# Latent attention with rotary keys, gated depthwise convolution and final normalisation

A Trainium2 kernel in Tile, and a series of changes to it. Each change is traced through the code, then its result is given.

The kernel projects a 1024 × 1024 activation into latent queries, latent keys and values, rotary parts and gates, runs eight causal attention heads, and then applies a gated depthwise convolution block with layer normalisation and a final norm. The operands of the large fp32 products are split into a high and a low F32R part, and `mm3` accumulates three products in PSUM; the Scalar engine evacuates and applies table functions while Vector and GpSimd do the elementwise work. The first stage keeps its scratch in pool `ar`, its scaled input in `ax` and its PSUM tiles in `pa`; all three are closed before the attention pools open, and query rotary, gate and attention results pass through DRAM tiles. Every SBUF and PSUM buffer is a tile of some tag, with a number of slots set by its call or its pool: a tile takes its slot at its first write and gives it up after its last reader. The framework derives the semaphores between engines and DMA queues from those reads and writes.

## The inputs

The reference program's inputs, by name, type and shape:

~~~text
x: float32 [1, 1024, 1024]
positions: int32 [1, 1024]
final_norm_g: float32 [1024]
mla_norm_g: float32 [1, 1024]
mla_w_in: float32 [1, 1024, 1728]
mla_q_norm_g: float32 [1, 384]
mla_w_qb: float32 [1, 384, 1536]
mla_kv_norm_g: float32 [1, 256]
mla_w_kvb: float32 [1, 256, 2048]
mla_w_out: float32 [1, 1024, 1024]
conv_norm_g: float32 [1, 1024]
conv_w_in: float32 [1, 1024, 3072]
conv_b_in: float32 [1, 3072]
conv_dw_w: float32 [1, 31, 1024]
conv_dw_b: float32 [1, 1024]
conv_ln_g: float32 [1, 1024]
conv_ln_b: float32 [1, 1024]
conv_w_out: float32 [1, 1024, 1024]
conv_b_out: float32 [1, 1024]
~~~

## The kernel

This version passes the check below.

~~~python
import math
from contextlib import ExitStack
import concourse.bass as bass
import concourse.tile as tile
from concourse import mybir
from concourse.masks import make_identity
from concourse._compat import with_exitstack
F32 = mybir.dt.float32
F32R = mybir.dt.float32r
BF16 = mybir.dt.bfloat16
I32 = mybir.dt.int32
AF = mybir.ActivationFunctionType
ALU = mybir.AluOpType
AX = mybir.AxisListType
PSUM = bass.MemoryType.PSUM
P = 128
T = 1024
D = 1024
KD = D // P
NH = 8
CK = 31
NTAP = 16
CH = 512
HC = CH // 2
NQL = 3
NKV = 2
QSCALE = 1.0 / math.sqrt(192.0)
_COLS = {}
_NC = 0
for _name, _n in (
    ("g0", 8), ("gq", 3), ("gkv", 2), ("g1", 8), ("ba", 8), ("bb", 8), ("bg", 8),
    ("dwb", 8), ("lng", 8), ("lnb", 8), ("bout", 8), ("gf", 8),
    ("dwe", 8 * NTAP), ("dwo", 8 * NTAP), ("freq", 1), ("sgn", 1), ("halfpi", 1),
):
    _COLS[_name] = _NC
    _NC += _n
_TWO_PI = 2.0 * math.pi
def _short_parts():
    parts, rest = [], _TWO_PI
    for ulp in (2.0 ** -9, 2.0 ** -21, 2.0 ** -33):
        q = math.floor(rest / ulp) * ulp
        parts.append(q)
        rest -= q
    parts.append(rest)
    return parts
_PI_PARTS = _short_parts()
@with_exitstack
def hybrid_body(ctx, tc, xT, xP, pos, cols, w1a, w1b, wqr, wqk, wv, wo, wc, we, out):
    nc = tc.nc
    v, s, g, pe, sp = nc.vector, nc.scalar, nc.gpsimd, nc.tensor, nc.sync
    const = ctx.enter_context(tc.tile_pool(name="const", bufs=1))
    wp = ctx.enter_context(tc.tile_pool(name="wp", bufs=2))
    col = const.tile([P, _NC], F32, name="col")
    sp.dma_start(col, cols)
    def cc(name, i=0):
        k = _COLS[name] + i
        return col[:, k : k + 1]
    ident = const.tile([P, P], F32, name="ident")
    make_identity(nc, ident)
    ones = const.tile([P, P], F32, name="ones")
    g.memset(ones, 1.0)
    small = ctx.enter_context(tc.tile_pool(name="small", bufs=1))
    ngsum = const.tile([P, 8 * NTAP], F32, name="ngsum")
    dwb2 = const.tile([P, 8], F32, name="dwb2")
    ropeS = [[tc.dram_tile([P, T], F32, name=f"ropeS{k}{p_}") for p_ in range(2)]
             for k in range(4)]
    gateS = [tc.dram_tile([P, T], F32, name=f"gateS{h}") for h in range(NH)]
    ogS = [[tc.dram_tile([P, CH], F32, name=f"ogS{h}{c}") for c in range(2)] for h in range(NH)]
    def load_w(src, n, nm, alloc=None):
        if alloc is None:
            def alloc(name):
                return wp.tile([P, 1024], F32R, tag="w", bufs=5, name=name)
        raw = wp.tile([P, 1024], F32, tag="wraw", name=f"wr_{nm}")
        sp.dma_start(raw[:, :n], src)
        hi = alloc(f"wh_{nm}")
        s.activation(hi[:, :n], raw[:, :n], AF.Copy)
        lo = alloc(f"wl_{nm}")
        g.tensor_tensor(lo[:, :n], raw[:, :n], hi[:, :n].bitcast(F32), ALU.subtract)
        return hi, lo
    def mm3(ps, wh, wl, xh, xl, start, stop):
        pe.matmul(ps, wh, xh, start=start, stop=False)
        pe.matmul(ps, wh, xl, start=False, stop=False)
        pe.matmul(ps, wl, xh, start=False, stop=stop)
    def inv_sqrt(srcs, ntok, inv_n, eps, alloc, nm, extra=None):
        nt = ntok // P
        ps = alloc(f"cs{nm}")
        for t_ in range(nt):
            for i, src in enumerate(srcs):
                pe.matmul(ps[:, t_ : t_ + 1], src[:, sl(t_)], ones[:, 0:1],
                          start=(i == 0), stop=(i == len(srcs) - 1))
        ms = small.tile([P, 8], F32, tag="ms", bufs=3, name=f"ms{nm}")[:, :nt]
        rt = small.tile([P, 8], F32, tag="rt", bufs=4, name=f"rt{nm}")[:, :nt]
        sq = small.tile([P, 8], F32, tag="sq", bufs=2, name=f"sq{nm}")[:, :nt]
        if extra is None:
            v.tensor_scalar(ms, ps[:, :nt], inv_n, eps, ALU.mult, ALU.add)
        else:
            v.tensor_tensor(ms, ps[:, :nt], extra, ALU.mult)
            v.tensor_tensor(ms, ms, extra, ALU.mult)
            v.tensor_scalar(ms, ms, inv_n, eps, ALU.mult, ALU.add)
        s.activation(sq, ms, AF.Sqrt)
        v.reciprocal(rt, sq)
        v.tensor_tensor(sq, rt, rt, ALU.mult)
        v.scalar_tensor_tensor(sq, ms, -0.5, sq, ALU.mult, ALU.mult)
        v.scalar_tensor_tensor(rt, sq, 1.5, rt, ALU.add, ALU.mult)
        return rt
    def spread(rt, ntok, alloc, nm):
        ps = alloc(f"bc{nm}")
        for t_ in range(ntok // P):
            pe.matmul(ps[:, sl(t_)], rt[:, t_ : t_ + 1].to_broadcast([P, P]), ident,
                      start=True, stop=True)
        return ps
    def halves(ap):
        return ap.rearrange("p (b n) -> p b n", b=2)
    def sl(k, n=P):
        return slice(k * n, (k + 1) * n)
    es_mid = ExitStack()
    long = ctx.enter_context(tc.tile_pool(name="long", bufs=8))
    def long_tile(shape, dtype, nm):
        return long.tile(shape, dtype, tag="long", name=nm)
    midk = es_mid.enter_context(tc.tile_pool(name="midk", bufs=1, reuse_waits="tile"))
    krh = midk.tile([P, T], F32R, name="krh")
    krl = midk.tile([P, T], F32R, name="krl")
    qnh = [long_tile([P, T], F32R, f"qnh{i}") for i in range(NQL)]
    qnl = [long_tile([P, T], F32R, f"qnl{i}") for i in range(NQL)]
    kvh = [long_tile([P, T], F32R, f"kvh{i}") for i in range(NKV)]
    kvl = [midk.tile([P, T], F32R, name=f"kvl{i}") for i in range(NKV)]
    es_ar = ExitStack()
    ar = es_ar.enter_context(tc.tile_pool(name="ar", bufs=1, reuse_waits="tile"))
    es_ax = ExitStack()
    ax = es_ax.enter_context(tc.tile_pool(name="ax", bufs=1, side="right", reuse_waits="tile"))
    es_ap = ExitStack()
    pa = es_ap.enter_context(tc.tile_pool(name="pa", bufs=1, space=PSUM, reuse_waits="tile"))
    def tmp(nm):
        return ar.tile([P, T], F32, tag="tmp", bufs=4, name=nm)
    xgh = [ax.tile([P, T], F32R, name=f"xgh{k}") for k in range(KD)]
    xgl = [ax.tile([P, T], F32R, name=f"xgl{k}") for k in range(KD)]
    def pacc(nm):
        return pa.tile([P, CH], F32, tag="acc", bufs=6, name=nm)
    def pstat(nm):
        return pa.tile([P, CH], F32, tag="stat", bufs=2, name=nm)
    acc3 = [[pacc(f"acc3_{m}{c}") for c in range(2)] for m in range(3)]
    ssum = ar.tile([P, T], F32, name="ssum")
    for k in range(KD):
        xs = ax.tile([P, T], F32, tag="xs", bufs=2, name=f"xs{k}")
        wh, wl = None, None
        for c in range(2):
            sp.dma_start(xs[:, sl(c, CH)], xT[sl(k), sl(c, CH)])
            if c == 0:
                wh, wl = load_w(w1a[k], 384, f"a{k}")
        for c in range(2):
            ch = sl(c, CH)
            s.activation(xgh[k][:, ch], xs[:, ch], AF.Copy, scale=cc("g0", k))
            v.scalar_tensor_tensor(
                xgl[k][:, ch], xs[:, ch], cc("g0", k), xgh[k][:, ch].bitcast(F32),
                ALU.mult, ALU.subtract)
            for m in range(3):
                mm3(acc3[m][c], wh[:, sl(m)], wl[:, sl(m)], xgh[k][:, ch], xgl[k][:, ch],
                    k == 0, k == KD - 1)
        if k == 0:
            s.activation(ssum, xs, AF.Square)
        else:
            sq = tmp(f"sq{k}")
            s.activation(sq, xs, AF.Square)
            g.tensor_tensor(ssum, sq, ssum, ALU.add)
    cosT = ar.tile([P, T], F32, name="cosT")
    sinT = ar.tile([P, T], F32, name="sinT")
    MAGIC = 1.5 * 2.0 ** 23
    BIG = MAGIC * 4096.0
    LIM = 3.1415925
    p1, p2, p3, p4 = _PI_PARTS
    for c in range(2):
        ch = sl(c, CH)
        def ttile(nm):
            return ar.tile([P, CH], F32, tag=f"trig_{nm}", name=f"trig_{nm}{c}")
        ang, nn, nh = ttile("ang"), ttile("nn"), ttile("nh")
        sp.dma_start(nn.bitcast(I32), pos[ch].partition_broadcast(P))
        v.tensor_copy(ang, nn.bitcast(I32))
        v.tensor_scalar(ang, ang, cc("freq"), None, ALU.mult)
        v.tensor_scalar(nn, ang, 1.0 / _TWO_PI, None, ALU.mult)
        v.tensor_scalar(nn, nn, MAGIC, None, ALU.add)
        v.tensor_scalar(nn, nn, -MAGIC, None, ALU.add)
        v.tensor_scalar(nh, nn, BIG, None, ALU.add)
        v.tensor_scalar(nh, nh, -BIG, None, ALU.add)
        v.tensor_tensor(nn, nn, nh, ALU.subtract)
        for part in (p1, p2, p3, p4):
            for t_ in (nh, nn):
                v.scalar_tensor_tensor(ang, t_, -part, ang, ALU.mult, ALU.add)
        v.tensor_scalar(nn, ang, 1.0 / _TWO_PI, None, ALU.mult)
        v.tensor_scalar(nn, nn, MAGIC, None, ALU.add)
        v.tensor_scalar(nn, nn, -MAGIC, None, ALU.add)
        v.scalar_tensor_tensor(ang, nn, -p1, ang, ALU.mult, ALU.add)
        v.scalar_tensor_tensor(ang, nn, -(p2 + p3 + p4), ang, ALU.mult, ALU.add)
        v.tensor_scalar(ang, ang, LIM, -LIM, ALU.min, ALU.max)
        s.activation(nh, ang, AF.Abs)
        s.activation(sinT[:, ch], ang, AF.Sin)
        s.activation(cosT[:, ch], nh, AF.Sin, bias=cc("halfpi"), scale=-1.0)
    def spread_sb(dst, rt, nm):
        for c in range(2):
            ps = spread(rt[:, 4 * c : 4 * c + 4], CH, pstat, f"{nm}{c}")
            s.activation(dst[:, sl(c, CH)], ps, AF.Copy)
    def lat_norm(zg, zs, n, gname, dh, dl, nm):
        Fc = inv_sqrt([zs], T, 1.0 / (n * P), 1e-6, pstat, nm, extra=Rc)
        Fr = small.tile([P, 8], F32, tag="Fr", bufs=2, name=f"Fr{nm}")
        v.tensor_tensor(Fr, Fc, Rc, ALU.mult)
        F = tmp(f"F{nm}")
        spread_sb(F, Fr, nm)
        for i in range(n):
            v.scalar_tensor_tensor(zg[i], zg[i], cc(gname, i), F, ALU.mult, ALU.mult)
            s.activation(dh[i], zg[i], AF.Copy)
            g.tensor_tensor(dl[i], zg[i], dh[i].bitcast(F32), ALU.subtract)
    def lat_evac(ps, zg, zs, i, nm):
        for c in range(2):
            s.activation(zg[i][:, sl(c, CH)], ps[c], AF.Copy)
        if i == 0:
            s.activation(zs, zg[i], AF.Square)
        else:
            sq = tmp(f"zsq{nm}{i}")
            s.activation(sq, zg[i], AF.Square)
            g.tensor_tensor(zs, sq, zs, ALU.add)
    def in_tile(n):
        wh, wl = load_w(w1b[n], 1024, f"b{n}")
        ps = []
        for c in range(2):
            ch = sl(c, CH)
            ps.append(pacc(f"ps_b{n}{c}"))
            for k in range(KD):
                mm3(ps[c], wh[:, sl(k)], wl[:, sl(k)], xgh[k][:, ch], xgl[k][:, ch],
                    k == 0, k == KD - 1)
        return ps
    def ztiles(n, nm):
        return [ar.tile([P, T], F32, tag="zg", bufs=3, name=f"zg{nm}{i}") for i in range(n)]
    zgkv = ztiles(NKV, "kv")
    zskv = tmp("zskv")
    for i in range(NKV):
        lat_evac(acc3[i], zgkv, zskv, i, "kv")
    kp = ar.tile([P, T], F32, tag="zg", bufs=3, name="kp")
    for c in range(2):
        s.activation(kp[:, sl(c, CH)], acc3[2][c], AF.Copy)
    ps_q0 = in_tile(0)
    R = ar.tile([P, T], F32, name="R")
    Rc = inv_sqrt([ssum], T, 1.0 / D, 1e-6, pstat, "R")
    spread_sb(R, Rc, "R")
    v.tensor_tensor(kp, kp, R, ALU.mult)
    lat_norm(zgkv, zskv, NKV, "gkv", kvh, kvl, "kv")
    kp2 = ar.tile([P, T], F32, tag="zg", bufs=3, name="kp2")
    for a in range(4):
        b = a ^ 1
        sp.dma_start(kp2[32 * a : 32 * a + 32, :], kp[32 * b : 32 * b + 32, :])
    v.tensor_tensor(kp, kp, cosT, ALU.mult)
    v.scalar_tensor_tensor(kp2, kp2, cc("sgn"), sinT, ALU.mult, ALU.mult)
    v.tensor_tensor(kp, kp, kp2, ALU.add)
    s.activation(krh, kp, AF.Copy)
    v.tensor_tensor(krl, kp, krh.bitcast(F32), ALU.subtract)
    def gate_tile(h):
        ps = in_tile(NQL + h)
        gt = tmp(f"gt{h}")
        for c in range(2):
            v.tensor_tensor(gt[:, sl(c, CH)], ps[c], R[:, sl(c, CH)], ALU.mult)
        s.activation(gt, gt, AF.Silu)
        sp.dma_start(gateS[h], gt)
    zgq = ztiles(NQL, "q")
    zsq_ = tmp("zsq_")
    for i in range(NQL):
        ps = in_tile(i) if i else ps_q0
        lat_evac(ps, zgq, zsq_, i, "q")
    lat_norm(zgq, zsq_, NQL, "gq", qnh, qnl, "q")
    def rope_pair(pr):
        ab = []
        for j in range(2):
            wh, wl = load_w(wqr[2 * pr + j], 384, f"qr{pr}{j}")
            t_ = ar.tile([P, T], F32, tag="zg", bufs=3, name=f"qr{pr}{j}")
            for c in range(2):
                ch = sl(c, CH)
                ps = pacc(f"ps_qr{pr}{j}{c}")
                for k in range(NQL):
                    mm3(ps, wh[:, sl(k)], wl[:, sl(k)], qnh[k][:, ch], qnl[k][:, ch],
                        k == 0, k == NQL - 1)
                s.activation(t_[:, ch], ps, AF.Copy, scale=QSCALE)
            ab.append(t_)
        A, B = ab
        for j in range(2):
            t1, t2 = tmp(f"rt1{pr}{j}"), tmp(f"rt2{pr}{j}")
            v.tensor_tensor(t1, A if j == 0 else B, cosT, ALU.mult)
            g.tensor_tensor(t2, B if j == 0 else A, sinT, ALU.mult)
            v.tensor_tensor(t1, t1, t2, ALU.subtract if j == 0 else ALU.add)
            hi = ar.tile([P, T], F32R, tag="rhi", bufs=1, name=f"rh{pr}{j}")
            s.activation(hi, t1, AF.Copy)
            v.tensor_tensor(t2, t1, hi.bitcast(F32), ALU.subtract)
            sp.dma_start(ropeS[j][pr], hi.bitcast(F32))
            sp.dma_start(ropeS[2 + j][pr], t2)
    for h in range(6):
        gate_tile(h)
    rope_pair(0)
    rope_pair(1)
    gate_tile(6)
    gate_tile(7)
    es_ap.close()
    es_ax.close()
    es_ar.close()
    es_b = ExitStack()
    b2 = es_b.enter_context(tc.tile_pool(name="b2", bufs=2, side="right", reuse_waits="tile"))
    b1 = es_b.enter_context(tc.tile_pool(name="b1", bufs=1, reuse_waits="tile"))
    psS_p = es_b.enter_context(tc.tile_pool(name="psS", bufs=2, space=PSUM, reuse_waits="tile"))
    psT_p = es_b.enter_context(tc.tile_pool(name="psT", bufs=2, space=PSUM, reuse_waits="tile"))
    psA_p = es_b.enter_context(tc.tile_pool(name="psA", bufs=2, space=PSUM, reuse_waits="tile"))
    identb = b1.tile([P, P], BF16, name="identb")
    v.tensor_copy(identb, ident)
    maskb = b1.tile([P, P], BF16, name="maskb")
    g.memset(maskb, 0.0)
    g.affine_select(
        out=maskb, in_=maskb, compare_op=ALU.is_ge, fill=-1e30,
        base=0, pattern=[[-1, P]], channel_multiplier=1,
    )
    heads = {}
    vpair = {}
    def proj(h):
        rq = b2.tile([P, T], F32R, tag="rq", name=f"rq{h}")
        for kind in range(4):
            sp.dma_start(rq[32 * kind : 32 * kind + 32, :].bitcast(F32),
                         ropeS[kind][h // 4][32 * (h % 4) : 32 * (h % 4) + 32, :])
        gt = b2.tile([P, T], F32, tag="gate", name=f"gateB{h}")
        sp.dma_start(gt, gateS[h])
        wh, wl = load_w(wqk[h], 640, f"qk{h}")
        q_h = b2.tile([P, T], F32R, tag="qh", name=f"qh{h}")
        q_l = b2.tile([P, T], F32R, tag="ql", name=f"ql{h}")
        k_h = b2.tile([P, T], F32R, tag="kh", name=f"kh{h}")
        k_l = b2.tile([P, T], F32R, tag="kl", name=f"kl{h}")
        for dst_h, dst_l, sh_, sl_, n, off, scale in (
            (q_h, q_l, qnh, qnl, NQL, 0, QSCALE),
            (k_h, k_l, kvh, kvl, NKV, NQL, 1.0),
        ):
            for c in range(2):
                ch = sl(c, CH)
                ps = psA_p.tile([P, CH], F32, tag="acc", name=f"pj{h}{off}{c}")
                for k in range(n):
                    mm3(ps, wh[:, sl(off + k)], wl[:, sl(off + k)], sh_[k][:, ch], sl_[k][:, ch],
                        k == 0, k == n - 1)
                s.activation(dst_h[:, ch], ps, AF.Copy, scale=scale)
                v.scalar_tensor_tensor(dst_l[:, ch], ps, scale, dst_h[:, ch].bitcast(F32),
                                       ALU.mult, ALU.subtract)
        if h % 2 == 0:
            wh, wl = load_w(wv[h // 2], 512, f"v{h}")
            vh = b2.tile([P, KD, 256], F32R, tag="vh", name=f"vh{h}")
            vl = b2.tile([P, KD, 256], F32R, tag="vl", name=f"vl{h}")
            for t2 in range(KD // 2):
                ps = psA_p.tile([P, CH], F32, tag="acc", name=f"pv{h}{t2}")
                for a in range(2):
                    tk = sl(2 * t2 + a)
                    for k in range(NKV):
                        pa_ = ps[:, sl(a, 256)]
                        w_h, w_l = wh[:, sl(k, 256)], wl[:, sl(k, 256)]
                        pe.matmul(pa_, kvh[k][:, tk], w_h, start=(k == 0), stop=False)
                        pe.matmul(pa_, kvl[k][:, tk], w_h, start=False, stop=False)
                        pe.matmul(pa_, kvh[k][:, tk], w_l, start=False, stop=(k == NKV - 1))
                dh = vh[:, 2 * t2 : 2 * t2 + 2, :].rearrange("p a b -> p (a b)")
                dl = vl[:, 2 * t2 : 2 * t2 + 2, :].rearrange("p a b -> p (a b)")
                s.activation(dh, ps, AF.Copy)
                v.tensor_tensor(dl, ps, dh.bitcast(F32), ALU.subtract)
            vpair[h // 2] = (vh, vl)
        heads[h] = (q_h, q_l, k_h, k_l, rq, gt)
    probs = {}
    def score(h, i):
        q_h, q_l, k_h, k_l, rq, _ = heads[h]
        nk = (i + 1) * P
        ps = psS_p.tile([P, T], F32, tag="S", name=f"S{h}_{i}")
        if i == 0:
            chunks, off = [(0, 256)], 0
        elif i == 4:
            chunks, off = [(0, 384), (384, 640)], 128
        else:
            chunks, off = [(a, min(a + CH, nk)) for a in range(0, nk, CH)], 0
        qs = sl(i)
        for a, b in chunks:
            o_ = ps[:, off + a : off + b]
            ks = slice(a, b)
            diag = a <= i * P < b
            pe.matmul(o_, q_h[:, qs], k_h[:, ks], start=True, stop=False)
            pe.matmul(o_, q_h[:, qs], k_l[:, ks], start=False, stop=False)
            if diag:
                pe.matmul(ps[:, off + i * P : off + nk], identb, maskb, start=False, stop=False)
            pe.matmul(o_, q_l[:, qs], k_h[:, ks], start=False, stop=False)
            pe.matmul(o_, rq[:, qs], krh[:, ks], start=False, stop=False)
            pe.matmul(o_, rq[:, qs], krl[:, ks], start=False, stop=True)
        st = b1.tile([P, 3], F32, tag="st", bufs=8, name=f"st{h}_{i}")
        v.tensor_reduce(st[:, 0:1], ps[:, off : off + nk], AX.X, ALU.max, negate=True)
        pr = b1.tile([P, T], F32, tag="P", bufs=6, name=f"P{h}_{i}")
        s.activation(pr[:, :nk], ps[:, off : off + nk], AF.Exp, bias=st[:, 0:1],
                     accum_out=st[:, 1:2])
        v.reciprocal(st[:, 2:3], st[:, 1:2])
        g.tensor_scalar(pr[:, :nk], pr[:, :nk], st[:, 2:3], 1.0, ALU.mult, ALU.mult)
        probs[h, i] = pr
    def attend(h, c):
        vh, vl = vpair[h // 2]
        vs = sl(h % 2)
        gt = heads[h][5]
        po = psA_p.tile([P, CH], F32, tag="acc", name=f"po{h}{c}")
        nj = 4 * (c + 1)
        for j in range(nj):
            il0 = max(0, j - 4 * c)
            pt = psT_p.tile([P, CH], F32, tag="T", name=f"T{h}{c}{j}")
            for il in range(il0, 4):
                pe.transpose(pt[:, sl(il)], probs[h, 4 * c + il][:, sl(j)], ident)
            hi = b1.tile([P, CH], F32R, tag="pth", bufs=4, name=f"pth{h}{c}{j}")
            lo = b1.tile([P, CH], F32R, tag="ptl", bufs=4, name=f"ptl{h}{c}{j}")
            n0 = il0 * P
            m0 = n0
            if il0 == 3:
                m0 = 2 * P
                g.memset(hi[:, m0:n0].bitcast(F32), 0.0)
                g.memset(lo[:, m0:n0].bitcast(F32), 0.0)
            s.activation(hi[:, n0:], pt[:, n0:], AF.Copy)
            v.tensor_tensor(lo[:, n0:], pt[:, n0:], hi[:, n0:].bitcast(F32), ALU.subtract)
            mm3(po[:, m0:], vh[:, j, vs], vl[:, j, vs], hi[:, m0:], lo[:, m0:],
                j == 0, j == nj - 1)
        og = b1.tile([P, CH], F32, tag="og", bufs=2, name=f"og{h}{c}")
        v.tensor_tensor(halves(og), po.rearrange("p (n b) -> p b n", b=2),
                        gt[:, sl(c, CH)].rearrange("p (n b) -> p b n", b=2), ALU.mult)
        (g if (h, c) == (NH - 1, 1) else sp).dma_start(ogS[h][c], og)
    proj(0)
    pending = None
    for h in range(NH):
        for i in range(8):
            score(h, i)
            if i == 1 and pending is not None:
                attend(*pending)
                pending = None
            if i == 3 and h + 1 < NH:
                proj(h + 1)
            if i == 5:
                attend(h, 0)
        pending = (h, 1)
    attend(*pending)
    es_b.close()
    es_mid.close()
    act = ctx.enter_context(tc.tile_pool(name="act", bufs=8, reuse_waits="tile"))
    keep = ctx.enter_context(tc.tile_pool(name="keep", bufs=1, reuse_waits="tile"))
    pc = ctx.enter_context(tc.tile_pool(name="pc", bufs=5, space=PSUM, reuse_waits="tile"))
    pcv = ctx.enter_context(tc.tile_pool(name="pcv", bufs=1, space=PSUM, reuse_waits="tile"))
    x1 = [[keep.tile([P, CH], F32, name=f"x1_{c}{m}") for m in range(KD)] for c in range(2)]
    LP = NTAP
    mix = ctx.enter_context(tc.tile_pool(name="mix", bufs=8, reuse_waits="tile"))
    def mix_tile(shape, dtype, nm):
        return mix.tile(shape, dtype, tag="mix", name=nm)
    def act_tile(grp, nm):
        if grp == "A":
            both = long_tile([P, 2, CH], F32R, f"a_{nm}")
        elif grp == "B":
            both = mix_tile([P, 2, CH], F32R, f"a_{nm}")
        else:
            both = act.tile([P, 2, CH], F32R, tag="act", name=f"a_{nm}")
        return both[:, 0, :], both[:, 1, :]
    def gemm_step(ps, wh, wl, xs_, k, cols=slice(None)):
        mm3(ps, wh[:, sl(k)], wl[:, sl(k)], xs_[k][0][:, cols], xs_[k][1][:, cols],
            k == 0, k == KD - 1)
    def gemm(ps, wh, wl, xs_, mid=None, cols=slice(None)):
        for k in range(KD):
            gemm_step(ps, wh, wl, xs_, k, cols)
            if k == KD // 2 - 1 and mid is not None:
                mid()
    def acc_tile(nm):
        return pc.tile([P, CH], F32, tag="acc", name=nm)
    def stat_tile(nm):
        return pcv.tile([P, CH], F32, tag="av", bufs=2, name=nm)
    v.scalar_tensor_tensor(ngsum, col[:, _COLS["dwe"] : _COLS["dwe"] + 8 * NTAP], -1.0,
                           col[:, _COLS["dwo"] : _COLS["dwo"] + 8 * NTAP],
                           ALU.mult, ALU.subtract)
    v.tensor_scalar(dwb2, col[:, _COLS["dwb"] : _COLS["dwb"] + 8], -2.0, None, ALU.mult)
    dpool = ctx.enter_context(tc.tile_pool(name="dpool", bufs=1, reuse_waits="tile"))
    lsum0 = dpool.tile([P, CH], F32, name="lsum0")
    def conv_tile(nm):
        return dpool.tile([P, 2, CH], F32, tag="dcv", bufs=KD, name=nm)
    es_d = ExitStack()
    dp = es_d.enter_context(tc.tile_pool(name="dp", bufs=2, reuse_waits="tile"))
    def pk_tile(nm):
        return dp.tile([P, CH], F32, tag="pk", bufs=3, name=nm)
    es_c = ExitStack()
    cp = es_c.enter_context(tc.tile_pool(name="cp", bufs=2, reuse_waits="tile"))
    h2 = {}
    ogt = {}
    for c in range(2):
        ogt[c] = []
        for h in range(NH):
            hi, lo = act_tile("AB"[c], f"og{c}{h}")
            raw = lo.bitcast(F32)
            sp.dma_start(raw, ogS[h][c])
            s.activation(hi, raw, AF.Copy)
            v.tensor_tensor(lo, raw, hi.bitcast(F32), ALU.subtract)
            ogt[c].append((hi, lo))
    ctx.enter_context(tc.manual_schedule(engines={mybir.EngineType.PE}))
    c_sq = {}
    c_rt = {}
    def o_tile(c, m, mid=None):
        ch = sl(c, CH)
        wh, wl = load_w(wo[m], 1024, f"o{c}{m}")
        xr = conv_tile(f"xr{c}{m}")[:, 0, :]
        sp.dma_start(xr, xP[sl(m), ch])
        ps = acc_tile(f"o{c}{m}")
        gemm(ps, wh, wl, ogt[c], mid)
        v.tensor_tensor(x1[c][m], ps, xr, ALU.add)
        if m == 0:
            sq_sum = cp.tile([P, CH], F32, tag="sqs", bufs=2, name=f"sqs{c}")
            s.activation(sq_sum, x1[c][m], AF.Square)
            c_sq[c] = [sq_sum, None]
        else:
            sq = pk_tile(f"csq{c}{m}")
            s.activation(sq, x1[c][m], AF.Square)
            if m < KD - 1:
                v.tensor_tensor(c_sq[c][0], c_sq[c][0], sq, ALU.add)
            c_sq[c][1] = sq
    def o_stats(c):
        c_rt[c] = inv_sqrt(c_sq[c], CH, 1.0 / D, 1e-6, stat_tile, f"c{c}")
    def o_norm(c):
        rb = spread(c_rt[c], CH, stat_tile, f"c{c}")
        h2[c] = []
        for m in range(KD):
            hi, lo = act_tile("CA"[c], f"h2{c}{m}")
            ht = conv_tile(f"ht{c}{m}")[:, 0, :]
            v.scalar_tensor_tensor(ht, x1[c][m], cc("g1", m), rb, ALU.mult, ALU.mult)
            s.activation(hi, ht, AF.Copy)
            (g if c == 1 and m % 3 else v).tensor_tensor(lo, ht, hi.bitcast(F32), ALU.subtract)
            h2[c].append((hi, lo))
    for m in range(KD):
        o_tile(0, m)
    o_tile(1, 0, mid=lambda: o_stats(0))
    o_norm(0)
    for m in range(1, KD):
        o_tile(1, m)
    dcv = []
    def load_ab(ct):
        return load_w(wc[8 + ct], 1024, f"cb{ct}"), load_w(wc[ct], 1024, f"ca{ct}")
    wab = load_ab(0)
    for ct in range(KD):
        u = mix_tile([P, 2, LP + CH], F32, f"u{ct}")
        g.memset(u[:, :, :LP], 0.0)
        (wbh, wbl), (wah, wal) = wab
        def u_part(c):
            return u[:, :, LP + c * HC : LP + (c + 1) * HC]
        def end_b(c, psb):
            s.activation(u_part(c), halves(psb), AF.Sigmoid, bias=cc("bb", ct))
        def end_a(c, psa):
            v.scalar_tensor_tensor(u_part(c), halves(psa), cc("ba", ct), u_part(c),
                                   ALU.add, ALU.mult)
        def half_b(c, mid=None):
            psb = acc_tile(f"cb{ct}{c}")
            gemm(psb, wbh, wbl, h2[c], mid)
            end_b(c, psb)
        def half_a(c):
            psa = acc_tile(f"ca{ct}{c}")
            gemm(psa, wah, wal, h2[c])
            end_a(c, psa)
        def tap(tile_or_name, i):
            if isinstance(tile_or_name, str):
                return cc(tile_or_name, ct * NTAP + i)
            return tile_or_name[:, ct * NTAP + i : ct * NTAP + i + 1]
        d_ = conv_tile(f"dcv{ct}")
        dcv.append(d_)
        su = dp.tile([P, LP + CH], F32, tag="su", bufs=1, name=f"su{ct}")
        av = pcv.tile([P, CH], F32, tag="av", bufs=2, name=f"av{ct}")
        cv = pcv.tile([P, CH], F32, tag="cv", name=f"cv{ct}")
        edge = small.tile([P, 1], F32, tag="edge", name=f"edge{ct}")
        def conv(n0, n1):
            def lag(src, i):
                return src[:, LP - i + n0 : LP - i + n1]
            E, O = u[:, 0, :], u[:, 1, :]
            a_, c_, bo, ev = av[:, n0:n1], cv[:, n0:n1], d_[:, 1, n0:n1], d_[:, 0, n0:n1]
            s.activation(bo, lag(O, 0), AF.Copy, scale=tap("dwo", 0))
            for i in range(1, NTAP - 1):
                pk = pk_tile(f"pk{ct}_{n0}_{i}")[:, : n1 - n0]
                s.activation(pk, lag(O, i), AF.Copy, scale=tap("dwo", i))
                g.tensor_tensor(bo, bo, pk, ALU.add)
            s0 = LP + n0 if n0 else 0
            v.tensor_tensor(su[:, s0 : LP + n1], E[:, s0 : LP + n1], O[:, s0 : LP + n1], ALU.add)
            s.activation(a_, lag(E, 0), AF.Identity, bias=cc("dwb", ct), scale=tap("dwe", 0))
            s.activation(c_, lag(su, 0), AF.Identity, bias=dwb2[:, ct : ct + 1],
                         scale=tap(ngsum, 0))
            for i in range(1, NTAP):
                v.scalar_tensor_tensor(a_, lag(E, i), tap("dwe", i), a_, ALU.mult, ALU.add)
            for i in range(1, NTAP - 1):
                v.scalar_tensor_tensor(c_, lag(su, i), tap(ngsum, i), c_, ALU.mult, ALU.add)
            if n0 == 0:
                v.tensor_copy(ev[:, 0:1], a_[:, 0:1])
            else:
                v.tensor_tensor(ev[:, 0:1], a_[:, 0:1], edge, ALU.add)
            v.tensor_tensor(ev[:, 1:], a_[:, 1:], bo[:, :-1], ALU.add)
            if n1 < CH:
                v.tensor_copy(edge, bo[:, -1:])
            v.tensor_tensor(bo, a_, bo, ALU.add)
            v.scalar_tensor_tensor(bo, lag(su, NTAP - 1), tap("dwe", NTAP - 1), bo,
                                   ALU.mult, ALU.subtract)
            v.tensor_tensor(bo, bo, c_, ALU.subtract)
        if ct == 0:
            half_b(0, mid=lambda: o_stats(1))
            o_norm(1)
            half_a(0)
            es_c.close()
            conv(0, HC)
            half_b(1)
            half_a(1)
            wab = load_ab(1)
            conv(HC, CH)
        else:
            half_b(0)
            half_b(1)
            half_a(0)
            half_a(1)
            if ct + 1 < KD:
                wab = load_ab(ct + 1)
            conv(0, CH)
        d0 = dcv[ct][:, :, :HC]
        if ct == 1:
            v.tensor_tensor(halves(lsum0), dcv[0][:, :, :HC], d0, ALU.add)
        elif ct > 1:
            v.tensor_tensor(halves(lsum0), halves(lsum0), d0, ALU.add)
    es_d.close()
    ep = ctx.enter_context(tc.tile_pool(name="ep", bufs=1, reuse_waits="tile"))
    y = {}
    sgs = {}
    ln_t = {}
    ln_rt = {}
    def ln_part(c, m):
        return dcv[m][:, :, c * HC : (c + 1) * HC]
    def gate_tile2(m, mid=None):
        wh, wl = load_w(wc[16 + m], 1024, f"cg{m}")
        sg2 = mix_tile([P, 2, CH], F32, f"sgt{m}")
        for c in range(2):
            ps = acc_tile(f"cg{c}{m}")
            gemm(ps, wh, wl, h2[c], mid if c == 0 else None)
            sg = sg2[:, c, :]
            s.activation(sg, ps, AF.Silu, bias=cc("bg", m))
            sgs[c, m] = sg
    def ln_mean(c):
        if c == 0:
            t_ = lsum0
        else:
            t_ = ep.tile([P, CH], F32, tag="lns", bufs=2, name="lns1")
            v.tensor_tensor(halves(t_), ln_part(c, 0), ln_part(c, 1), ALU.add)
            for m in range(2, KD):
                v.tensor_tensor(halves(t_), halves(t_), ln_part(c, m), ALU.add)
        ps = stat_tile(f"lnm{c}")
        pe.matmul(ps, ones, t_, start=True, stop=True)
        mu = ep.tile([P, CH], F32, tag="mu", bufs=2, name=f"mu{c}")
        s.activation(mu, ps, AF.Copy, scale=1.0 / D)
        for m in range(KD):
            d_ = ln_part(c, m)
            (g if m % 3 == 2 else v).tensor_tensor(d_, d_, halves(mu), ALU.subtract)
            if m == 0:
                s.activation(halves(t_), d_, AF.Square)
            else:
                sq = ep.tile([P, CH], F32, tag="sq", bufs=2, name=f"lsq{c}{m}")
                s.activation(halves(sq), d_, AF.Square)
                v.tensor_tensor(t_, t_, sq, ALU.add)
        ln_t[c] = t_
    def ln_stats(c):
        ln_rt[c] = inv_sqrt([ln_t[c]], CH, 1.0 / D, 1e-5, stat_tile, f"l{c}")
    def ln_spread(c):
        return spread(ln_rt[c], CH, stat_tile, f"l{c}")
    def ln_apply(c, rb):
        y[c] = []
        for m in range(KD):
            d_ = ln_part(c, m)
            v.tensor_tensor(d_, d_, halves(rb), ALU.mult)
            s.activation(d_, d_, AF.Silu, bias=cc("lnb", m), scale=cc("lng", m))
            v.tensor_tensor(d_, d_, halves(sgs[c, m]), ALU.mult)
            hi, lo = act_tile("CA"[c], f"y{c}{m}")
            s.activation(halves(hi), d_, AF.Copy)
            (v if m % 2 else g).tensor_tensor(halves(lo), d_, halves(hi.bitcast(F32)),
                                              ALU.subtract)
            y[c].append((hi, lo))
    for m in range(5):
        gate_tile2(m)
    ln_mean(0)
    gate_tile2(5)
    ln_mean(1)
    gate_tile2(6, mid=lambda: ln_stats(0))
    rb0 = ln_spread(0)
    gate_tile2(7, mid=lambda: ln_stats(1))
    ln_apply(0, rb0)
    kept = {}
    def e_weights(part, m):
        if m in kept:
            return kept[m]
        if part == 0 and m < 5:
            return load_w(we[m], 1024, f"e{part}{m}")
        if part == 0 or m == 0:
            def alloc(nm):
                return mix_tile([P, 1024], F32R, nm)
        else:
            def alloc(nm):
                return act.tile([P, 1024], F32R, tag="act", name=nm)
        kept[m] = load_w(we[m], 1024, f"e{part}{m}", alloc)
        return kept[m]
    e_sq = {}
    e_rt = {}
    e_gx = {}
    PARTS = [(0, 0, CH), (1, 0, HC), (1, HC, CH)]
    def e_tile(part, m, order, mid=None):
        c, n0, n1 = PARTS[part]
        w_ = n1 - n0
        wh, wl = e_weights(part, m)
        ps = acc_tile(f"e{part}{m}")[:, :w_]
        gemm(ps, wh, wl, y[c], mid, cols=slice(n0, n1))
        x_ = x1[c][m][:, n0:n1]
        v.scalar_tensor_tensor(x_, ps, cc("bout", m), x_, ALU.add, ALU.add)
        if m == order[0]:
            sq_sum = ep.tile([P, CH], F32, tag="lns", bufs=2, name=f"fsqs{part}")[:, :w_]
            s.activation(sq_sum, x_, AF.Square)
            e_sq[part] = [sq_sum, None]
        else:
            sq = ep.tile([P, CH], F32, tag="sq", bufs=2, name=f"fsq{part}{m}")[:, :w_]
            s.activation(sq, x_, AF.Square)
            if m != order[-1]:
                v.tensor_tensor(e_sq[part][0], e_sq[part][0], sq, ALU.add)
            e_sq[part][1] = sq
    def e_stats(part):
        _, n0, n1 = PARTS[part]
        e_rt[part] = inv_sqrt(e_sq[part], n1 - n0, 1.0 / D, 1e-6, stat_tile, f"e{part}")
    def e_out(part):
        c, n0, n1 = PARTS[part]
        rb = spread(e_rt[part], n1 - n0, stat_tile, f"e{part}")[:, : n1 - n0]
        for m in range(KD):
            x_ = x1[c][m][:, n0:n1]
            v.scalar_tensor_tensor(x_, x_, cc("gf", m), rb, ALU.mult, ALU.mult)
            sp.dma_start(out[sl(m), c * CH + n0 : c * CH + n1], x_)
    order = list(range(KD))
    for m in order:
        e_tile(0, m, order)
        if m == 0:
            ln_apply(1, ln_spread(1))
    order = [5, 6, 7, 0, 1, 2, 3, 4]
    for part in (1, 2):
        for i, m in enumerate(order):
            e_tile(part, m, order, mid=(lambda: e_stats(part - 1)) if i == 1 else None)
            if i == 2:
                e_out(part - 1)
    e_stats(2)
    e_out(2)
_ORDER = ["xT", "xP", "pos", "cols", "w1a", "w1b", "wqr", "wqk", "wv", "wo", "wc", "we"]
def _layout(inp):
    import numpy as np
    f = {k: np.asarray(a) for k, a in inp.items()}
    d = {}
    d["xT"] = f["x"][0].T
    d["xP"] = d["xT"].reshape(D, 2, HC, 2).transpose(0, 1, 3, 2).reshape(D, T)
    d["pos"] = f["positions"][0]
    def mt(w):
        K, M = w.shape
        return w.reshape(K // P, P, M // P, P).transpose(2, 1, 0, 3).reshape(M // P, P, K)
    cols = np.zeros((P, _NC), np.float32)
    def put(name, vec):
        n = vec.size // P
        cols[:, _COLS[name] : _COLS[name] + n] = vec.reshape(n, P).T
    put("g0", f["mla_norm_g"][0])
    put("gq", f["mla_q_norm_g"][0])
    put("gkv", f["mla_kv_norm_g"][0])
    put("g1", f["conv_norm_g"][0])
    b_in = f["conv_b_in"][0]
    put("ba", b_in[:D])
    put("bb", b_in[D : 2 * D])
    put("bg", b_in[2 * D :])
    put("dwb", f["conv_dw_b"][0])
    put("lng", f["conv_ln_g"][0])
    put("lnb", f["conv_ln_b"][0])
    put("bout", f["conv_b_out"][0])
    put("gf", f["final_norm_g"])
    dw = f["conv_dw_w"][0][::-1].reshape(CK, 8, P).transpose(2, 1, 0)
    for name, first in (("dwe", 0), ("dwo", 1)):
        taps = dw[:, :, first::2]
        at = cols[:, _COLS[name] : _COLS[name] + 8 * NTAP].reshape(P, 8, NTAP)
        at[:, :, : taps.shape[2]] = taps
        cols[:, _COLS[name] : _COLS[name] + 8 * NTAP] = at.reshape(P, 8 * NTAP)
    p = np.arange(P)
    inv = (10000.0 ** (-np.arange(0, 64, 2) / 64)).astype(np.float32)
    cols[:, _COLS["freq"]] = inv[p % 32]
    cols[:, _COLS["sgn"]] = np.where((p // 32) % 2 == 0, -1.0, 1.0)
    cols[:, _COLS["halfpi"]] = np.float32(math.pi / 2)
    d["cols"] = cols
    w = f["mla_w_in"][0]
    kpe = w[:, 640:704]
    first = np.concatenate([w[:, 384:640], kpe, kpe], axis=1)
    d["w1a"] = first.reshape(KD, P, 384)
    d["w1b"] = np.concatenate([mt(w[:, :384]), mt(w[:, 704:])], axis=0)
    wq = f["mla_w_qb"][0].reshape(384, NH, 192)
    rope = []
    for g4 in range(2):
        hs = slice(4 * g4, 4 * g4 + 4)
        for half in range(2):
            rope.append(wq[:, hs, 128 + 32 * half : 160 + 32 * half].reshape(384, P))
    d["wqr"] = np.concatenate([mt(r) for r in rope], axis=0)
    wkv = f["mla_w_kvb"][0].reshape(256, NH, 256)
    d["wqk"] = np.concatenate(
        [mt(wq[:, :, :128].reshape(384, NH * P)), mt(wkv[:, :, :128].reshape(256, NH * P))],
        axis=2)
    d["wv"] = (wkv[:, :, 128:].reshape(2, P, 4, 256).transpose(2, 1, 0, 3).reshape(4, P, 512))
    d["wo"] = mt(f["mla_w_out"][0])
    d["wc"] = mt(f["conv_w_in"][0])
    d["we"] = mt(f["conv_w_out"][0])
    return {k: np.ascontiguousarray(d[k]) for k in _ORDER}
def kernel(**inputs):
    import numpy as _np
    import concourse.bacc as _bacc
    import concourse.tile as _tile
    from concourse import mybir as _mybir
    from concourse.bass_utils import run_bass_kernel_spmd as _run
    nc = _bacc.Bacc("TRN2", target_bir_lowering=False, num_devices=1)
    laid = _layout(inputs)
    arrays, args = {}, []
    for name in _ORDER:
        a = laid[name]
        arrays[f"in_{name}_dram"] = a
        args.append(nc.dram_tensor(f"in_{name}_dram", a.shape, _mybir.dt.from_np(a.dtype),
                                   kind="ExternalInput").ap())
    args.append(nc.dram_tensor("out_0_dram", (D, T), _mybir.dt.float32,
                               kind="ExternalOutput").ap())
    with _tile.TileContext(nc, schedule_with_timeline_sim=True) as tc:
        hybrid_body(tc, *args)
    r = _run(nc, [arrays], core_ids=[0])
    got = r.results[0]["out_0_dram"]
    got = got.reshape(D, 2, 2, HC).transpose(1, 3, 2, 0)
    return _np.ascontiguousarray(got).reshape(1, T, D)
~~~

## The check

Each version is built for the chip and then run in the instruction-level simulator with its race detector on. The run must end, and the outputs must be finite and agree with the reference within bounds. A version can fail by a data race (a PSUM bank conflict among them), a semaphore race, a deadlock, NaN or inf, wrong values, a read of memory that it has not written, or a refusal by the build. The simulator fills memory that was never written with NaN and refuses most reads of bytes that still belong to an earlier tile. Tile gives a tile its slot at its first write; tiles of one tag take their slots in the order in which the code first writes them, while other ready work may be reordered; a deadlock over slots is found when the kernel is built.

## Change 1, to the kernel above

~~~diff
--- before.py
+++ after.py
@@ -228,12 +228,12 @@
                     k == 0, k == KD - 1)
         return ps
     def ztiles(n, nm):
-        return [ar.tile([P, T], F32, tag="zg", bufs=3, name=f"zg{nm}{i}") for i in range(n)]
+        return [ar.tile([P, T], F32, tag="zg", bufs=5, name=f"zg{nm}{i}") for i in range(n)]
     zgkv = ztiles(NKV, "kv")
     zskv = tmp("zskv")
     for i in range(NKV):
         lat_evac(acc3[i], zgkv, zskv, i, "kv")
-    kp = ar.tile([P, T], F32, tag="zg", bufs=3, name="kp")
+    kp = ar.tile([P, T], F32, tag="zg", bufs=5, name="kp")
     for c in range(2):
         s.activation(kp[:, sl(c, CH)], acc3[2][c], AF.Copy)
     ps_q0 = in_tile(0)
@@ -242,7 +242,7 @@
     spread_sb(R, Rc, "R")
     v.tensor_tensor(kp, kp, R, ALU.mult)
     lat_norm(zgkv, zskv, NKV, "gkv", kvh, kvl, "kv")
-    kp2 = ar.tile([P, T], F32, tag="zg", bufs=3, name="kp2")
+    kp2 = ar.tile([P, T], F32, tag="zg", bufs=5, name="kp2")
     for a in range(4):
         b = a ^ 1
         sp.dma_start(kp2[32 * a : 32 * a + 32, :], kp[32 * b : 32 * b + 32, :])
@@ -268,7 +268,7 @@
         ab = []
         for j in range(2):
             wh, wl = load_w(wqr[2 * pr + j], 384, f"qr{pr}{j}")
-            t_ = ar.tile([P, T], F32, tag="zg", bufs=3, name=f"qr{pr}{j}")
+            t_ = ar.tile([P, T], F32, tag="zg", bufs=5, name=f"qr{pr}{j}")
             for c in range(2):
                 ch = sl(c, CH)
                 ps = pacc(f"ps_qr{pr}{j}{c}")
~~~

The change raises `bufs` for tag `zg` in pool `ar` from 3 to 5 at every call: `ztiles`, `kp`, `kp2` and the tile `t_` in `rope_pair`. Two things are to be checked: whether `ar` with five `zg` slots fits in SBUF beside `ax`, `midk`, `long`, `wp` and `const`, and whether each `zg` slot is reused only after its earlier tile's last reader.

`const` holds `col` at 344 × 4 = 1376 B, three 512 B tiles and `dwb2`, and `small` holds twelve 32 B slots: 3.25 KiB together. `wp` has five `w` and two `wraw` slots of 4 KiB, 28 KiB; `long` has eight, 32 KiB; `midk` has four tiles, 16 KiB. That is 79.25 KiB.

`ar` holds four `tmp` slots, `ssum`, `cosT`, `sinT`, `R` and `rhi`, 36 KiB, three `trig_` tiles of 2 KiB, and now five `zg` slots, 20 KiB: 62 KiB. `ax` holds sixteen `xgh` and `xgl` tiles and two `xs` slots: 72 KiB. The sum is 213.25 KiB. The Trainium skill's page "SBUF — State Buffer" leaves about 208 KiB per partition after the descriptor scratch, so `ax`, opened after `ar`, has no room for its 72 KiB.

For reuse, `zgkv`, `kp`, `kp2` and `zgq[0]` fill five slots. `zgq[1]` waits for the readers in `lat_norm` or the rotary lines, none of which needs `zgq[1]`. The reuse is orderly, but the pools cannot be placed.

Verdict: the build refuses it.

Result: the version was refused by the build.

~~~text
ValueError: Not enough space for pool "ax" with 72 kb per partition, max_allocated=0 in MemoryType.SB. There was 66.59375 kb per partition left
  Pool allocated at kernel.py:130
  line 815, in kernel: hybrid_body(tc, *args)
~~~

## Change 2, to the kernel above

~~~diff
--- before.py
+++ after.py
@@ -141,7 +141,7 @@
     acc3 = [[pacc(f"acc3_{m}{c}") for c in range(2)] for m in range(3)]
     ssum = ar.tile([P, T], F32, name="ssum")
     for k in range(KD):
-        xs = ax.tile([P, T], F32, tag="xs", bufs=2, name=f"xs{k}")
+        xs = ar.tile([P, T], F32, tag="zg", bufs=5, name=f"xs{k}")
         wh, wl = None, None
         for c in range(2):
             sp.dma_start(xs[:, sl(c, CH)], xT[sl(k), sl(c, CH)])
@@ -207,7 +207,7 @@
         for i in range(n):
             v.scalar_tensor_tensor(zg[i], zg[i], cc(gname, i), F, ALU.mult, ALU.mult)
             s.activation(dh[i], zg[i], AF.Copy)
-            g.tensor_tensor(dl[i], zg[i], dh[i].bitcast(F32), ALU.subtract)
+            v.tensor_tensor(dl[i], zg[i], dh[i].bitcast(F32), ALU.subtract)
     def lat_evac(ps, zg, zs, i, nm):
         for c in range(2):
             s.activation(zg[i][:, sl(c, CH)], ps[c], AF.Copy)
@@ -228,12 +228,12 @@
                     k == 0, k == KD - 1)
         return ps
     def ztiles(n, nm):
-        return [ar.tile([P, T], F32, tag="zg", bufs=3, name=f"zg{nm}{i}") for i in range(n)]
+        return [ar.tile([P, T], F32, tag="zg", bufs=5, name=f"zg{nm}{i}") for i in range(n)]
     zgkv = ztiles(NKV, "kv")
     zskv = tmp("zskv")
     for i in range(NKV):
         lat_evac(acc3[i], zgkv, zskv, i, "kv")
-    kp = ar.tile([P, T], F32, tag="zg", bufs=3, name="kp")
+    kp = ar.tile([P, T], F32, tag="zg", bufs=5, name="kp")
     for c in range(2):
         s.activation(kp[:, sl(c, CH)], acc3[2][c], AF.Copy)
     ps_q0 = in_tile(0)
@@ -242,7 +242,7 @@
     spread_sb(R, Rc, "R")
     v.tensor_tensor(kp, kp, R, ALU.mult)
     lat_norm(zgkv, zskv, NKV, "gkv", kvh, kvl, "kv")
-    kp2 = ar.tile([P, T], F32, tag="zg", bufs=3, name="kp2")
+    kp2 = ar.tile([P, T], F32, tag="zg", bufs=5, name="kp2")
     for a in range(4):
         b = a ^ 1
         sp.dma_start(kp2[32 * a : 32 * a + 32, :], kp[32 * b : 32 * b + 32, :])
@@ -268,7 +268,7 @@
         ab = []
         for j in range(2):
             wh, wl = load_w(wqr[2 * pr + j], 384, f"qr{pr}{j}")
-            t_ = ar.tile([P, T], F32, tag="zg", bufs=3, name=f"qr{pr}{j}")
+            t_ = ar.tile([P, T], F32, tag="zg", bufs=5, name=f"qr{pr}{j}")
             for c in range(2):
                 ch = sl(c, CH)
                 ps = pacc(f"ps_qr{pr}{j}{c}")
~~~

The change places `xs` in tag `zg` of `ar`, sets every `zg` call to `bufs=5`, drops tag `xs` from `ax`, and moves the `lat_norm` subtract to the Vector engine. Two things are to be checked: whether `ar` with five `zg` slots and `ax` without `xs` fit in SBUF together, and whether `xs`, `zgkv`, `kp`, `kp2` and `zgq` get their slots in order without a circular wait.

`const` and `small` take 3.25 KiB, `wp` 28, `long` 32 and `midk` 16: 79.25 KiB. `ar` holds 36 KiB of `tmp`, `ssum`, `cosT`, `sinT`, `R` and `rhi`, 6 KiB of `trig_` tiles and five `zg` slots, 20 KiB: 62 KiB. `ax` now holds only sixteen `xgh` and `xgl` tiles, 64 KiB. The sum is 205.25 KiB, under the roughly 208 KiB that the Trainium skill's page "SBUF — State Buffer" leaves usable. All five call sites of `zg` state `bufs=5`.

First writes run `xs0` to `xs7`, `zgkv` twice, `kp`, `kp2`, `zgq` three times, then the four `rope_pair` tiles. `xs` readers need `col`, their own `xgh`, and `ssum` or a `tmp` slot that the GpSimd add into `ssum` frees, none of which waits for a later `zg` tile, so each `xs` frees its slot unaided. With all eight gone, `zgkv`, `kp`, `kp2` and `zgq[0]` make exactly five. `zgq[1]` and `zgq[2]` wait for `lat_norm` on `zgkv` and the lines ending in `krl`, which read `Rc`, `zskv`, `cosT` and `sinT`, never `zgq`. The `rope_pair` tiles take slots from these earlier tiles, whose readers read no `rope_pair` tile. The Vector subtract waits only for `s.activation(dh[i], zg[i], AF.Copy)`, which needs only the preceding Vector product. No wait closes on itself.

Verdict: it passes the check.

Result: the version passed the check.

## Change 3, to the kernel above

~~~diff
--- before.py
+++ after.py
@@ -228,12 +228,12 @@
                     k == 0, k == KD - 1)
         return ps
     def ztiles(n, nm):
-        return [ar.tile([P, T], F32, tag="zg", bufs=3, name=f"zg{nm}{i}") for i in range(n)]
+        return [ar.tile([P, T], F32, tag="zg", bufs=5, name=f"zg{nm}{i}") for i in range(n)]
     zgkv = ztiles(NKV, "kv")
     zskv = tmp("zskv")
     for i in range(NKV):
         lat_evac(acc3[i], zgkv, zskv, i, "kv")
-    kp = ar.tile([P, T], F32, tag="zg", bufs=3, name="kp")
+    kp = ar.tile([P, T], F32, tag="zg", bufs=5, name="kp")
     for c in range(2):
         s.activation(kp[:, sl(c, CH)], acc3[2][c], AF.Copy)
     ps_q0 = in_tile(0)
~~~

The change raises `bufs` for tag `zg` from 3 to 5 in `ztiles` and for `kp`, and leaves `kp2` and the tile `t_` in `rope_pair` at 3. Two things are to be checked: whether all `tile()` calls of tag `zg` in `ar` agree on `bufs`, and whether the slots that `zg` then reserves fit in SBUF beside `ax` and the other open pools.

In this code `xs` keeps its own tag in `ax`, so the first calls of tag `zg` are the two in `ztiles(NKV, "kv")`, each stating `bufs=5`, and then `kp`, also 5. After `in_tile(0)`, `R` and `lat_norm` comes `kp2 = ar.tile([P, T], F32, tag="zg", bufs=3, name="kp2")`. The tag is one set of slots in `ar` and has one count, already five. The `kp2` call asks for three and contradicts it, so the build stops there; the tile `t_` in `rope_pair` repeats the same 3 later.

The space is a second fault. `const`, `small`, `wp`, `long` and `midk` take 79.25 KiB; `ar` with five `zg` slots takes 62, and `ax` with sixteen 4 KiB tiles and two `xs` slots takes 72. That is 213.25 KiB against about 208 usable, by the Trainium skill's page "SBUF — State Buffer". The first fault is met first because it shows at the `kp2` call itself, while the size of `ar` is not final yet: `rhi` is asked for only in `rope_pair`.

Verdict: the build refuses it.

Result: the version was refused by the build.

~~~text
AssertionError: In a pool, same tags must have the same bufs, align_bytes and offset, but bufs 3 != 5 or align_bytes 32 != 32 or offset None != None for zg
  line 815, in kernel: hybrid_body(tc, *args)
  line 245, in hybrid_body: kp2 = ar.tile([P, T], F32, tag="zg", bufs=3, name="kp2")
~~~
